# A change to a kernel

A Trainium2 kernel in Tile. Each change is traced through the code before it is run; then its result is given, and at the end why.

## The inputs

From the reference program:

~~~python
D_MODEL = 1024
BATCH = 1
SEQ = 128
DEPTH = 2
DEC_BATCH = 1
DEC_SEQ = 512
PAST_LEN = 256
GRID_W = 64
N_MIXERS = 2
N_NA_LAYERS = (DEPTH + 1) // 2
N_SSM_LAYERS = DEPTH // 2
NA_HEADS = 16
HEAD_DIM = D_MODEL // NA_HEADS
ATTN_SCALE = HEAD_DIM ** -0.5
WIN_R = 8
WIN_C = 16
Q_BLOCK_C = 16
KEY_BLOCK_C = 2 * WIN_C
ATTN_Q_BLOCK = 128
SSM_GROUP = 16
SSM_GROUPS = D_MODEL // SSM_GROUP
SSM_STATE = 64
N_DIR = 2
D_FF = -(-8 * D_MODEL // (3 * 256)) * 256
N_MOD = 6
EPS = 1e-6
kernel_name = "hybrid_natten_s5_diffusion_step"
~~~

The reference program's inputs, by name, type and shape:

~~~text
x_prompt: float32 [1, 128, 1024]
x_sample: float32 [1, 512, 1024]
cache_k: float32 [1, 1, 256, 16, 64]
cache_v: float32 [1, 1, 256, 16, 64]
state_ssm_re: float32 [1, 1, 2, 64, 64]
state_ssm_im: float32 [1, 1, 2, 64, 64]
c: float32 [1, 1024]
c_ctx: float32 [1024]
norm_mix: float32 [2, 1024]
norm_ffn: float32 [2, 1024]
ada_w: float32 [2, 1024, 6144]
ada_b: float32 [2, 6144]
na_w_qkv: float32 [1, 1024, 3072]
na_w_o: float32 [1, 1024, 1024]
na_q_gain: float32 [1, 64]
na_k_gain: float32 [1, 64]
na_rpb: float32 [1, 16, 15, 31]
ssm_lambda_re: float32 [1, 2, 64, 64]
ssm_lambda_im: float32 [1, 2, 64, 64]
ssm_log_step: float32 [1, 2, 64]
ssm_b_re: float32 [1, 2, 64, 64, 16]
ssm_b_im: float32 [1, 2, 64, 64, 16]
ssm_c_re: float32 [1, 2, 64, 16, 64]
ssm_c_im: float32 [1, 2, 64, 16, 64]
ssm_d: float32 [1, 1024]
ssm_w_glu: float32 [1, 1024, 2048]
ffn_w1: float32 [2, 1024, 2816]
ffn_w3: float32 [2, 1024, 2816]
ffn_w2: float32 [2, 2816, 1024]
~~~

## The kernel

This version passes the check below. Parts that the changes do not touch are left out, as marked.

~~~python
import math
from contextlib import ExitStack
import numpy as np
import concourse.bass as bass
import concourse.tile as tile
from concourse import mybir
from concourse.masks import make_identity
F32 = mybir.dt.float32
F32R = mybir.dt.float32r
BF16 = mybir.dt.bfloat16
F16 = mybir.dt.float16
I32 = mybir.dt.int32
AF = mybir.ActivationFunctionType
ALU = mybir.AluOpType
AX = mybir.AxisListType
PSUM = bass.MemoryType.PSUM
DRAM = bass.MemoryType.DRAM
P = 128
D = 1024
KT = D // P
NTOK = 640
HALF = 320
NCTX = 128
HEADS = 16
HD = 64
NPAIR = HEADS // 2
PAST = 256
DFF = 2816
FT = DFF // P
EPS = 1e-6
NEG = -1.0e30
GROUPS = 64
GC = 16
TC = 8
GT = P // GC
NST = 64
NCOL = 81
WROW = 82
NPW = 9
LC = 16
LL = 64
MAGIC = 12582912.0
INV2PI = 1.0 / (2.0 * math.pi)
PI_A = 6.28125
PI_B = float(np.float32(np.uint32(int(np.float32(2 * math.pi - 6.28125).view(np.uint32)) & 0xFFFFF000).view(np.float32)))
PI_C = float(np.float32(2 * math.pi - PI_A - PI_B))
# ... lines 47 to 49 left out
FF_CHUNKS = (8, 8, 6)
BW = 2 * 648 + 16
NP = 96
SH, SC, GA = 0, 1, 2
KEY0 = (0, 64, 192, 256)
VT = {-1: (0,), 0: (1, 2), 1: (5, 6), 2: (6, 7), 3: (3, 4)}
BTYPE = (0, 1, 1, 2)
def tail_order(n, tail=4):
    r = [(m, h) for m in range(n - tail) for h in range(2)]
    return r + [(m, h) for h in range(2) for m in range(n - tail, n)]
def head_order(n, head=2):
    return [(m, h) for h in range(2) for m in range(head)] + [(m, h) for m in range(head, n) for h in range(2)]
def psplit(ap):
    v = ap.rearrange("p (t j) -> p t j", j=LC + LL)
    return ((0, v[:, :, 0:LC]), (1, v[:, :, LC:]))
class Kernel:
    def __init__(self, tc, a, o, dbg=None, stop=None):
        self.tc, self.nc, self.a, self.o, self.dbg, self.stop = tc, tc.nc, a, o, dbg or {}, stop
    def load_w(self, src, nk):
        nc = self.nc
        raw = self.wraw.tile([P, KT, P], F32, tag="wraw", name="wraw")
        nc.sync.dma_start(raw[:, :nk, :], src)
        pool, tag = self.wsets[self.wi % len(self.wsets)]
        self.wi += 1
        wh = pool.tile([P, KT, P], F32R, tag="wh" + tag, name="wh")
        wl = pool.tile([P, KT, P], F32R, tag="wl" + tag, name="wl")
        nc.scalar.activation(wh[:, :nk, :], raw[:, :nk, :], AF.Copy)
        nc.vector.tensor_tensor(wl[:, :nk, :], raw[:, :nk, :], wh[:, :nk, :], op=ALU.subtract)
        return wh, wl
    def wpool(self, es, name, raw, sets):
        self.wraw = es.enter_context(self.tc.tile_pool(name=name + "r", bufs=raw, side="right", reuse_waits="tile"))
        p = es.enter_context(self.tc.tile_pool(name=name, bufs=1, side="right", reuse_waits="tile"))
        self.wsets = [(p, f"{name}{i}") for i in range(sets)]
        self.wi = 0
    def htiles(self, raw=False):
        tiles = [[self.hp.tile([P, 4 * 648], F32R, tag=tag, name=tag) for _ in range(2)] for tag in ("hh", "hl")]
        parts = [[t[k // 4][:, (k % 4) * 648 : (k % 4) * 648 + NTOK] for k in range(KT)] for t in tiles]
        return (parts, tiles) if raw else parts
    def btiles(self, n):
        parts = []
        for _ in range(2):
            t = [self.bp.tile([P, BW], F32R, tag="b", name="bt") for _ in range((n + 1) // 2)]
            parts.append([t[k // 2][:, (k % 2) * 648 : (k % 2) * 648 + NTOK] for k in range(n)])
        return parts
    def linear(self, ps, w, h, nk, c0, n):
        nc = self.nc
        i = 0
        for k in range(nk):
            for x, y in ((0, 0), (0, 1), (1, 0)):
                nc.tensor.matmul(ps, w[x][:, k, :], h[y][k][:, c0 : c0 + n], start=(i == 0), stop=(i == 3 * nk - 1))
                i += 1
    def rstd(self, pool, ms, n, dim, mult=None):
        nc = self.nc
        r0 = pool.tile([P, n], F32, tag="rs_a", name="rs_a", bufs=1)
        nc.scalar.activation(r0, ms, AF.Abs_reciprocal_sqrt, bias=self.eps, scale=1.0 / dim)
        t = pool.tile([P, n], F32, tag="rs_b", name="rs_b", bufs=1)
# ... lines 106 to 113 left out
    def ada(self, layer, which, fts):
        nc = self.nc
        for ft in fts:
            raw = self.adap.tile([P, D], F32, tag="adaw", name="adaw")
            nc.sync.dma_start(raw, self.a["ada"][layer, which * KT + ft])
            for cond in range(2):
                junk = self.adap.tile([P, D], BF16, tag="adaj", name="adaj", bufs=1)
                nc.vector.scalar_tensor_tensor(
                    junk, raw, 1.0, self.cs[:, cond, :], op0=ALU.mult, op1=ALU.mult,
                    accum_out=self.macc[:, layer, which, ft, cond : cond + 1],
                )
            b = self.adab[:, layer, which, ft : ft + 1]
            dst = self.mod[:, layer, which, ft, :]
            src = self.macc[:, layer, which, ft, :]
            if which in (1, 4):
                gn = self.normg[:, layer, which // 3, ft : ft + 1]
                nc.vector.tensor_scalar(dst, src, b, 1.0, op0=ALU.add, op1=ALU.add)
                nc.vector.tensor_scalar(dst, dst, gn, None, op0=ALU.mult)
            else:
                nc.vector.tensor_scalar(dst, src, b, None, op0=ALU.add)
    def modcol(self, layer, which, ft, cond):
        return self.mod[:, layer, which, ft, cond : cond + 1]
    def sumsq_add(self, acc, x, first):
        nc = self.nc
        if first:
            nc.scalar.activation(acc, x, AF.Square)
        else:
            s = self.npool.tile([P, HALF], F32, tag="xr", name="sq", bufs=4)
            nc.scalar.activation(s, x, AF.Square)
            nc.vector.tensor_tensor(acc, acc, s, op=ALU.add)
    def modulate(self, x, rs, layer, sub, k, segs):
        nc = self.nc
        t = self.npool.tile([P, HALF], F32, tag="xr", name="xr", bufs=4)
        nc.vector.tensor_tensor(t, x, rs, op=ALU.mult)
        for c, ti in segs(t):
            nc.vector.tensor_scalar(
                ti, ti, self.modcol(layer, 3 * sub + SC, k, c), self.modcol(layer, 3 * sub + SH, k, c),
                op0=ALU.mult, op1=ALU.add,
            )
        return t
    def split(self, hi, lo, x):
        self.nc.scalar.activation(hi, x, AF.Copy)
        self.nc.vector.tensor_tensor(lo, x, hi, op=ALU.subtract)
    def norm_ms(self, acc):
        ms = self.aux.tile([P, HALF], F32, tag="aux", name="ms")
        self.nc.tensor.matmul(ms, self.ones, acc, start=True, stop=True)
        return ms
    def norm_split(self, half, ms, xsrc, hh, hl, layer, sub, segs):
        c0 = half * HALF
        rs = self.rstd(self.npool, ms, HALF, float(D))
        for k in range(KT):
            h = self.modulate(xsrc(k, c0), rs, layer, sub, k, segs)
            self.split(hh[k][:, c0 : c0 + HALF], hl[k][:, c0 : c0 + HALF], h)
    def residual(self, x, m, c0, ps, gate_which, layer):
        nc = self.nc
        xs = x[:, m, c0 : c0 + HALF]
        for (c, xi), (_, pi) in zip(psplit(xs), psplit(ps)):
            nc.vector.scalar_tensor_tensor(xi, pi, self.modcol(layer, gate_which, m, c), xi, op0=ALU.mult, op1=ALU.add)
    def move(self, dst, src):
        self.nc.sync.dma_start(dst.bitcast(F32), src.bitcast(F32))
    def dump(self, name, ap):
        if name in self.dbg:
            self.nc.sync.dma_start(self.dbg[name], ap)
    def run(self):
        tc, nc, a = self.tc, self.nc, self.a
        with ExitStack() as es:
            pool = lambda name, bufs=1, **kw: es.enter_context(tc.tile_pool(name=name, bufs=bufs, **kw))
# ... lines 181 to 183 left out
            self.ident = cp.tile([P, P], F32, name="ident")
            make_identity(nc, self.ident)
            self.ones = cp.tile([P, P], F32, name="ones")
            nc.gpsimd.memset(self.ones, 1.0)
            self.eps = cp.tile([P, 1], F32, name="eps")
            nc.gpsimd.memset(self.eps, EPS)
            self.halfpi = cp.tile([P, 1], F32, name="halfpi")
            nc.gpsimd.memset(self.halfpi, math.pi / 2)
            x0 = self.xp.tile([P, KT, NTOK], F32, tag="x", name="x0")
            self.cs = cp.tile([P, 2, D], F32, name="cs")
            self.adab = cp.tile([P, 2, 6, KT], F32, name="adab")
            nc.sync.dma_start(self.adab, a["ada_b"])
            self.normg = cp.tile([P, 2, 2, KT], F32, name="normg")
            nc.sync.dma_start(self.normg, a["norms"])
            self.macc = cp.tile([P, 2, 6, KT, 2], F32, name="macc")
            self.mod = cp.tile([P, 2, 6, KT, 2], F32, name="mod")
            self.lt = cp.tile([P, 7, GROUPS], F32, name="lt")
            self.e16 = cp.tile([P, 2, GROUPS], F32, name="e16")
            with ExitStack() as l0:
                self.adap = l0.enter_context(tc.tile_pool(name="adap", bufs=2, side="right"))
                self.wpool(l0, "w0", 2, 4)
                ot = self.attention_layer(x0)
            with ExitStack() as l0:
                self.adap = l0.enter_context(tc.tile_pool(name="adapf", bufs=1, side="right", reuse_waits="tile"))
                self.wpool(l0, "wf", 2, 4)
                self.accp, self.bp = pool("accp", 2, reuse_waits="tile"), pool("bp", 8, reuse_waits="tile")
                self.npool = l0.enter_context(tc.tile_pool(name="npool", bufs=2, side="right", reuse_waits="tile"))
                self.sp = l0.enter_context(tc.tile_pool(name="sp", bufs=1, side="right", reuse_waits="tile"))
                with tc.tile_pool(name="mmo", bufs=7, space=PSUM) as self.mm:
# ... lines 213 to 221 left out
            with ExitStack() as l1:
                self.adap = l1.enter_context(tc.tile_pool(name="adap1", bufs=2))
                self.npool = l1.enter_context(tc.tile_pool(name="npool1", bufs=2))
                self.wpool(l1, "w1", 3, 5)
                with tc.tile_pool(name="mmg", bufs=7, space=PSUM) as self.mm:
# ... lines 227 to 232 left out
    def attention_layer(self, x0):
        tc, nc, a = self.tc, self.nc, self.a
        with ExitStack() as es:
            pool = lambda name, bufs=1, **kw: es.enter_context(tc.tile_pool(name=name, bufs=bufs, **kw))
# ... lines 237 to 241 left out
            self.gain = self.ap.tile([P, P], F32, name="gain", bufs=1)
            self.gcol = self.ap.tile([P, 2], F32, name="gcol", bufs=1)
            self.mhalf = self.ap.tile([P, 8], F32, name="mhalf", bufs=1)
# ... lines 245 to 249 left out
            self.jobs = iter(jobs)
            self.jw, self.jqk, self.jv = [], {}, {}
            self.start(x0)
            ot = self.xp.tile([P, NPAIR, NTOK], F32, tag="x", name="ot")
            self.job()
            for hp in range(NPAIR):
                self.attend(hp, ot)
                if hp < NPAIR - 1:
                    self.job()
                    if hp % 2:
                        self.job()
                if hp == 1:
                    self.ssm_lambda(self.ap)
                for wh in (GA, 4, 3):
                    self.ada(0, wh, (hp,))
            self.dump("ot", ot)
            return ot
    def start(self, x0):
        nc, a = self.nc, self.a
        h = self.h
        ct = self.ap.tile([P, KT, 2], F32, name="condt", bufs=1)
        nc.sync.dma_start(ct, a["cond_t"])
        cr = self.ap.tile([1, 2 * D], F32, tag="vp", name="condr", bufs=3)
# ... lines 273 to 279 left out
        for i in range(4):
            ps = self.psT.tile([P, 512], F32, tag="pt", name="csps")
            nc.tensor.matmul(ps, self.ones[0:1, :], cr[:, i * 512 : (i + 1) * 512], start=True, stop=True)
            nc.scalar.activation(self.cs.rearrange("p c d -> p (c d)")[:, i * 512 : (i + 1) * 512], ps, AF.Silu)
        ms = [self.psS.tile([P, 512], F32, tag="s", name="ms") for _ in range(2)]
        for k in range(KT):
            sq = self.ap.tile([P, 2, NTOK], F32, tag="qkl", name="sq0")[:, 0, :]
# ... lines 287 to 290 left out
        sh = [self.mm.tile([P, 512], F32, tag="mm", name="shps") for _ in range(2)]
        for k in range(KT):
            raw = self.ap.tile([P, D], F32, tag="vp", name="adas", bufs=3)
# ... lines 294 to 297 left out
        row = self.ap.tile([P, 2, 512], F32, tag="qkl", name="shrow")[:2]
        tp = self.psT.tile([P, 512], F32, tag="pt", name="shT")
# ... lines 300 to 307 left out
        rs = self.ap.tile([P, 2, NTOK], F32, tag="qkh", name="rs0")
# ... lines 309 to 318 left out
        (kind, i), w = self.jw.pop(0)
        self.jqk[0] = [self.ap.tile([P, 2, NTOK], F32R, tag=tag, name=tag) for tag in ("qkh", "qkl")]
        ps = [self.mm.tile([P, 512], F32, tag="mm", name="qkps") for _ in range(3)]
        ps += [self.psS.tile([P, 512], F32, tag="s", name="qkps") for _ in range(2)]
# ... lines 323 to 334 left out
        for t in range(5):
            self.qk_store(n.pop(0), t, 1, 0)
            if t < 3:
                n.append(self.qk_norm(ps[t + 2][:, :256], 1))
    def fetch(self):
        job = next(self.jobs, None)
        if job is None:
            return
        src = self.a["w_qk" if job[0] == "qk" else "w_v"][job[1]]
        w = [self.load_w(src[i], KT) for i in range(2)]
        v = lambda ap: ap.rearrange("p a b -> p (a b)").rearrange("p (k n) -> p k n", n=256)
        self.jw.append((job, [[v(w[i][part]) for i in range(2)] for part in range(2)]))
    def token_matmuls(self, ps, t, w, k):
        for i, (x, y) in enumerate(((0, 0), (0, 1), (1, 0))):
            self.nc.tensor.matmul(
                ps, self.h[x][k][:, t * P : (t + 1) * P], w[y][k // 4][:, k % 4, :],
                start=(k == 0 and i == 0), stop=(k == KT - 1 and i == 2),
            )
    def job(self):
        self.fetch()
        (kind, i), w = self.jw.pop(0)
        if kind == "qk":
            self.jqk[i] = [self.ap.tile([P, 2, NTOK], F32R, tag=tag, name=tag) for tag in ("qkh", "qkl")]
        else:
            for pr in range(2):
                self.jv[2 * i + pr] = self.ap.tile([P, 3, 10, P], BF16, tag="vp", name="vp", bufs=3)
        pend = None
        for t0, n in ((0, 2), (2, 2), (4, 1)):
            ps = self.mm.tile([P, 512], F32, tag="mm", name="qkps")
            for t in range(t0, t0 + n):
                for k in range(KT):
                    self.token_matmuls(ps[:, (t - t0) * 256 : (t - t0 + 1) * 256], t, w, k)
                if t == t0 + n - 1:
                    if kind == "qk":
                        y = self.qk_norm(ps[:, : n * 256], n)
                    else:
                        self.v_split(i, ps[:, : n * 256].rearrange("p (t h d) -> p t h d", h=2, d=P), t0, n)
            if kind == "qk":
                if pend:
                    self.qk_store(*pend)
                pend = (y, t0, n, i)
        if kind == "qk":
            self.qk_store(*pend)
        else:
            for pr in range(2):
                self.v_rest(2 * i + pr)
    def qk_norm(self, ps, n):
        nc = self.nc
        v = lambda ap: ap.rearrange("p (t d) -> p t d", d=HD)
        g = 4 * n
        w = g * HD
        sq = self.ap.tile([P, 512], F32, tag="nn", name="sqn", bufs=2)[:, :w]
        nc.scalar.activation(sq, ps, AF.Square)
        ss = self.ap.tile([P, 8], F32, tag="ss", name="ss", bufs=4)[:, :g]
        nc.vector.tensor_reduce(ss, v(sq), axis=AX.X, op=ALU.add)
        nc.gpsimd.tensor_scalar(ss, ss, 1.0 / HD, EPS, op0=ALU.mult, op1=ALU.add)
        nc.gpsimd.tensor_tensor(ss, ss, self.mhalf[:, :g], op=ALU.pow)
        y = self.ap.tile([P, 512], F32, tag="yn", name="yn", bufs=2)[:, :w]
        nc.vector.tensor_tensor(v(y), v(ps), ss.unsqueeze(2).broadcast_to([P, g, HD]), op=ALU.mult)
        return y
    def qk_store(self, y, t0, n, hp):
        nc = self.nc
        if t0 == 0:
            kn = self.ap.tile([P, P], F32, tag="kn", name="kn", bufs=1)
            nc.gpsimd.tensor_tensor(kn, y[:, P : 2 * P], self.gain, op=ALU.mult)
            nc.sync.dma_start(self.o["new_k"][:, hp * P : (hp + 1) * P], kn)
        tq = self.psT.tile([P, 512], F32, tag="pt", name="tq")
        for i in range(2):
            for t in range(n):
                nc.tensor.transpose(tq[:, (i * n + t) * P : (i * n + t + 1) * P], y[:, (2 * t + i) * P : (2 * t + i + 1) * P], self.ident)
        for i in range(2):
            hi, lo = (d[:, i, t0 * P : (t0 + n) * P] for d in self.jqk[hp])
            src, g = tq[:, i * n * P : (i + 1) * n * P], self.gcol[:, i : i + 1]
            nc.scalar.activation(hi, src, AF.Copy, scale=g)
            nc.vector.scalar_tensor_tensor(lo, src, g, hi, op0=ALU.mult, op1=ALU.subtract)
    def v_parts(self, dst, src):
        nc = self.nc
        rr = self.ap.tile([P, 2, P], F32, tag="rr", name="rr")[:, : src.shape[1], :]
        nc.scalar.activation(dst(0), src, AF.Copy)
        nc.vector.tensor_tensor(rr, src, dst(0), op=ALU.subtract)
        nc.scalar.activation(dst(1), rr, AF.Copy)
        nc.vector.tensor_tensor(dst(2), rr, dst(1), op=ALU.subtract)
    def v_split(self, c, ps, t0, n):
        nc = self.nc
        if t0 == 0:
            y = self.ap.tile([P, 2 * P], F32, tag="rr", name="vnew")
            nc.scalar.activation(y, ps[:, 0].rearrange("p h d -> p (h d)"), AF.Copy)
            nc.sync.dma_start(self.o["new_v"][:, c * 2 * P : (c + 1) * 2 * P], y)
        for pr in range(2):
            vp = self.jv[2 * c + pr]
            self.v_parts(lambda i: vp[:, i, t0 : t0 + n, :], ps[:, :, pr, :])
    def v_rest(self, hp):
        nc, vp = self.nc, self.jv[hp]
        nc.vector.tensor_copy(vp[:HD, :, 5:8, :], vp[HD:, :, 1:4, :])
        nc.vector.tensor_copy(vp[HD:, :, 5:8, :], vp[:HD, :, 2:5, :])
        cv = self.ap.tile([P, 2, P], F32, tag="ck", name="cv", bufs=1)
        nc.sync.dma_start(cv, self.a["cache_v"][hp])
        self.v_parts(lambda i: vp[:, i, 8:10, :], cv)
    def attend(self, hp, ot):
        nc, a = self.nc, self.a
        ck = self.ap.tile([P, PAST], F32, tag="ck", name="ck", bufs=1)
        nc.sync.dma_start(ck, a["cache_k"][hp])
        c = [self.ap.tile([P, PAST], F32R, tag=tag, name=tag) for tag in ("ch", "cl")]
        nc.scalar.activation(c[0], ck, AF.Copy, scale=-1.0)
        nc.vector.scalar_tensor_tensor(c[1], ck, -1.0, c[0], op0=ALU.mult, op1=ALU.subtract)
        bm = [None, None]
        for j in range(2):
            bm[j] = self.ap.tile([P, 3, PAST], F32, tag="bm", name="bm")
            nc.sync.dma_start(bm[j], a["bias"][2 * hp + j])
        for b in range(-1, 4):
            qc = NCTX * (b + 1)
            otok = self.ap.tile([P, P], F32, tag="otok", name="otok")
            po = self.aux.tile([P, 512], F32, tag="aux", name="po")
            for j in range(2):
                self.unit(hp, c, j, b, qc, bm[j], po, otok)
            pt = po[:, 256 : 256 + P]
            nc.tensor.transpose(pt, otok, self.ident)
            if b < 0:
                dst = ot[:, hp, :].rearrange("p (t j) -> p t j", t=TC)[:, :, 0:LC]
                src = pt.rearrange("p (j t) -> p t j", t=TC)
                nc.scalar.activation(dst, src, AF.Copy)
            else:
                for g in range(2):
                    dst = ot[:, hp, :].rearrange("p (c j) -> p c j", c=TC)[:, :, LC:].rearrange("p c (r g) -> p c r g", g=8)[:, :, :, 2 * b + g]
                    src = pt[:, g * 64 : (g + 1) * 64].rearrange("p (r c) -> p c r", c=8)
                    nc.scalar.activation(dst, src, AF.Copy)
    def unit(self, hp, c, j, b, qc, bm, po, otok):
        nc = self.nc
        rows = slice(j * HD, (j + 1) * HD)
        qk, vp = self.jqk[hp], self.jv[hp]
        s = self.psS.tile([P, 512], F32, tag="s", name="s")
        p = self.ap.tile([P, 512], F32, tag="p", name="p")
        sm = self.ap.tile([P, 8], F32, tag="sm", name="sm", bufs=4)
        three = ((0, 0), (0, 1), (1, 0))
        n, kc = (P, 0) if b < 0 else (PAST, NCTX + KEY0[b])
        for i, (x, y) in enumerate(three):
            nc.tensor.matmul(s[:, :n], qk[x][rows, 0, qc : qc + P], qk[y][rows, 1, kc : kc + n], start=(i == 0), stop=(i == 2))
        if b < 0:
            nc.vector.tensor_reduce(sm[:, 0:1], s[:, :n], axis=AX.X, op=ALU.max, negate=True)
            nc.scalar.activation(p[:, :n], s[:, :n], AF.Exp, bias=sm[:, 0:1], accum_out=sm[:, 1:2])
        else:
            n = 2 * PAST
            for i, (x, y) in enumerate(three):
                nc.tensor.matmul(s[:, PAST:], qk[x][rows, 0, qc : qc + P], c[y][rows, :], start=(i == 0), stop=(i == 2))
            nc.vector.tensor_reduce(sm[:, 3:4], s[:, PAST:], axis=AX.X, op=ALU.min)
            nc.vector.tensor_tensor_reduce(
                s[:, :PAST], s[:, :PAST], bm[:, BTYPE[b], :], -1.0, sm[:, 3:4], op0=ALU.add, op1=ALU.min, accum_out=sm[:, 0:1]
            )
            nc.scalar.activation(p, s, AF.Exp, bias=sm[:, 0:1], scale=-1.0, accum_out=sm[:, 1:2])
        nc.vector.reciprocal(sm[:, 2:3], sm[:, 1:2])
        pt = self.psT.tile([P, 512], F32, tag="pt", name="pt")
        nt = n // P
        for i in range(nt):
            nc.tensor.transpose(pt[:, i * P : (i + 1) * P], p[:, i * P : (i + 1) * P], self.ident)
        ph = self.ap.tile([P, 512], F16, tag="ph", name="ph")
        pl = self.ap.tile([P, 512], F16, tag="pl", name="pl")
        nc.scalar.activation(ph[:, :n], pt[:, :n], AF.Copy)
        nc.vector.tensor_tensor(pl[:, :n], pt[:, :n], ph[:, :n], op=ALU.subtract)
        vt = VT[b] + ((8, 9) if b >= 0 else ())
        o = po[:, j * HD : (j + 1) * HD]
        i = 0
        for t, v in enumerate(vt):
            for x, part in ((ph, 0), (ph, 1), (ph, 2), (pl, 0), (pl, 1)):
                nc.tensor.matmul(
                    o, x[:, t * P : (t + 1) * P], vp[:, part, v, j * HD : (j + 1) * HD],
                    start=(i == 0), stop=(i == 5 * nt - 1),
                )
                i += 1
        nc.scalar.activation(otok[:, j * HD : (j + 1) * HD], o, AF.Copy, scale=sm[:, 2:3])
    def attention_out(self, ot):
        nc, a = self.nc, self.a
        o = self.htiles()
        for k in range(KT):
            self.split(o[0][k], o[1][k], ot[:, k, :])
        x = self.xp.tile([P, KT, NTOK], F32, tag="x", name="x1")
        self.x = x
        for k in range(0, KT, 2):
            nc.sync.dma_start(x[:, k : k + 2, :], a["x_new"][:, k : k + 2, :])
        self.acc = [self.accp.tile([P, HALF], F32, tag="acc", name="acc") for _ in range(2)]
        w = {}
        for m, half in tail_order(KT):
            if m not in w:
                w[m] = self.load_w(a["w_o"][m], KT)
            c0 = half * HALF
            ps = self.mm.tile([P, HALF], F32, tag="mm", name="mmps")
            self.linear(ps, w[m], o, KT, c0, HALF)
            self.residual(x, m, c0, ps, GA, 0)
            self.sumsq_add(self.acc[half], x[:, m, c0 : c0 + HALF], m == 0)
        self.dump("x1", x)
    def ffn(self, layer):
        tc = self.tc
        with tc.tile_pool(name="mmf", bufs=6, space=PSUM) as self.mm, \
                tc.tile_pool(name="auxf", bufs=2, space=PSUM) as self.aux:
            self.ffn_body(layer)
    def ffn_body(self, layer):
        nc, a, x = self.nc, self.a, self.x
        h = self.btiles(KT)
        acc, self.acc = self.acc, [self.accp.tile([P, HALF], F32, tag="acc", name="acc") for _ in range(2 * (1 - layer))]
        for half in range(2):
# ... lines 534 to 538 left out
        for ci, nf in enumerate(FF_CHUNKS):
# ... lines 540 to 542 left out
            for f, half in head_order(nf, 2 if ci == 0 else 0):
# ... lines 544 to 546 left out
                p1 = self.mm.tile([P, HALF], F32, tag="mm", name="p1")
                p3 = self.mm.tile([P, HALF], F32, tag="mm", name="p3")
                self.linear(p1, w[f][0], h, KT, c0, HALF)
                self.linear(p3, w[f][1], h, KT, c0, HALF)
                s = self.npool.tile([P, HALF], F32, tag="xr", name="silu", bufs=4)
# ... lines 552 to 560 left out
            for m, half in tail_order(KT, 4 if last else 0):
# ... lines 562 to 564 left out
                ps = self.mm.tile([P, HALF], F32, tag="mm", name="p2")
# ... lines 566 to 575 left out
        for _ in self.bg:
            pass
    def cmul(self, e, outr, outi, ar, ai, br, bi, tmp, neg=False):
        e.tensor_tensor(outr, ar, br, op=ALU.mult)
        e.tensor_tensor(tmp, ai, bi, op=ALU.mult)
        e.tensor_tensor(outr, outr, tmp, op=ALU.subtract)
        e.tensor_tensor(outi, ar, bi, op=ALU.mult)
        e.tensor_tensor(tmp, ai, br, op=ALU.mult)
        e.tensor_tensor(outi, outi, tmp, op=ALU.add)
    def trig_arg(self, out, th, t):
        e = self.nc.vector
        e.tensor_scalar(t, th, INV2PI, MAGIC, op0=ALU.mult, op1=ALU.add)
        e.tensor_scalar(t, t, -MAGIC, None, op0=ALU.add)
        for i, c in enumerate((PI_A, PI_B, PI_C)):
            e.scalar_tensor_tensor(out, t, -c, out if i else th, op0=ALU.mult, op1=ALU.add)
        e.tensor_scalar(out, out, PI32, -PI32, op0=ALU.min, op1=ALU.max)
# ... lines 592 to 604 left out
    def ssm_lambda(self, pool):
        nc, e = self.nc, self.nc.vector
        lam = pool.tile([P, 12, GROUPS], F32, name="lam", bufs=1)
        nc.sync.dma_start(lam[:, 0:3], self.a["ssm_lam"])
        lre, lim, step, th, mag, t, r, r8, u = (lam[:, i] for i in range(9))
        ib = lam[:, 9].bitcast(I32)
        are, aim, fre, fim, m8, c8, s8 = (self.lt[:, i] for i in range(7))
        self.exp(step, step, t, r, ib)
        e.tensor_tensor(th, lim, step, op=ALU.mult)
        e.tensor_tensor(mag, lre, step, op=ALU.mult)
        e.tensor_scalar(u, mag, float(TC), None, op0=ALU.mult)
        self.exp(m8, u, t, r, ib)
        self.exp(mag, mag, t, r, ib)
        self.trig_arg(r, th, t)
        e.tensor_scalar(th, th, float(TC), None, op0=ALU.mult)
        self.trig_arg(r8, th, t)
        nc.scalar.activation(aim, r, AF.Sin)
        nc.scalar.activation(s8, r8, AF.Sin)
        nc.scalar.activation(t, r, AF.Abs)
        nc.scalar.activation(u, r8, AF.Abs)
        nc.scalar.activation(are, t, AF.Sin, bias=self.halfpi, scale=-1.0)
        nc.scalar.activation(c8, u, AF.Sin, bias=self.halfpi, scale=-1.0)
        e.tensor_tensor(are, are, mag, op=ALU.mult)
        e.tensor_tensor(aim, aim, mag, op=ALU.mult)
        v, w = lam[:, 10], lam[:, 11]
        e.tensor_tensor(v, lre, lre, op=ALU.mult)
        e.tensor_tensor(w, lim, lim, op=ALU.mult)
        e.tensor_tensor(v, v, w, op=ALU.add)
        e.reciprocal(v, v)
        e.tensor_scalar(u, are, -1.0, None, op0=ALU.add)
        e.tensor_tensor(fre, u, lre, op=ALU.mult)
        e.tensor_tensor(t, aim, lim, op=ALU.mult)
        e.tensor_tensor(fre, fre, t, op=ALU.add)
        e.tensor_tensor(fre, fre, v, op=ALU.mult)
        e.tensor_tensor(fim, aim, lre, op=ALU.mult)
        e.tensor_tensor(t, u, lim, op=ALU.mult)
        e.tensor_tensor(fim, fim, t, op=ALU.subtract)
        e.tensor_tensor(fim, fim, v, op=ALU.mult)
    def ssm_prep(self):
        nc, a = self.nc, self.a
        sp, e = self.sp, nc.vector
        G, L = GROUPS, 2 * NST
        are, aim, fre, fim, _, c8, s8 = (self.lt[:, i] for i in range(7))
        qd = self.dp.tile([2 * KT, TC, 2, 4, L], F32, name="qd")
        ch = sp.tile([P, 5, G], F32, tag="tmp", name="chain")
        t = ch[:, 4]
        v, n = (fre, fim), (ch[:, 0], ch[:, 1])
        for k in range(TC):
            ps = self.aux.tile([P, 512], F32, tag="aux", name="zT")
            for i in range(2):
                nc.tensor.transpose(ps[:G, i * L : (i + 1) * L], v[i], self.ident)
            z = sp.tile([G, 2, L], F32, tag="qb", name="zk")
# ... lines 657 to 665 left out
        pt = sp.tile([P, 2, NPW, G], F32, name="ptab")
        ch = sp.tile([P, 5, G], F32, tag="tmp", name="chain")
# ... lines 668 to 681 left out
        self.bbp = sp.tile([P, 2, GT // 2, 3, GC], F32, name="bbp")
        nc.gpsimd.memset(self.bbp.rearrange("p i g k c -> p (i g k c)"), 0.0)
        dcol = sp.tile([48, G], F32, name="dcol")
        nc.sync.dma_start(dcol[32:48], a["ssm_d"])
        yield
        self.bd = self.dp.tile([KT, P, 2, GT, L], F32, name="bd")
        self.cd = self.dp.tile([KT, 2, P, 2, GT // 2, P], F32, name="cd")
        self.md = self.dp.tile([KT, 2, P, GT // 2, P], F32, name="md")
        self.ed = self.dp.tile([KT, P, 2, GT, NCOL], F32, name="ed")
# ... lines 691 to 705 left out
    def rotations(self, g0, c8, s8):
        nc, sp = self.nc, self.sp
        et = sp.tile([P, 2, GT, LL + 1 + NCOL], F32, tag="A", name="etab")
# ... lines 709 to 714 left out
        while n < LL:
            tmp = sp.tile([P, GT, 32], F32, tag="etmp", name="etmp")[:, :, :n]
# ... lines 717 to 721 left out
    def store_rotations(self, ct, et):
        nc = self.nc
        g0 = ct * GT
        en, ex = et[:, :, :, : LL + 1], et[:, :, :, LL + 1 :]
        e = nc.gpsimd
        for i in range(2):
            e.tensor_copy(ex[:NST, i, :, 0 : LC + 1], en[:NST, i, :, 1 : LC + 2])
            e.tensor_copy(ex[:NST, i, :, LC + 1 :], en[:NST, i, :, 1:])
            e.tensor_copy(ex[NST:, i, :, 0 : LC + 1], en[NST:, i, :, LC::-1])
            e.tensor_copy(ex[NST:, i, :, LC + 1 :], en[NST:, i, :, LL:0:-1])
            e.tensor_copy(self.e16[:, i, g0 : g0 + GT], en[:, i, :, LC])
        e.dma_start(self.ed[ct].rearrange("p i g c -> p (i g) c"), ex.rearrange("p i g c -> p (i g) c"))
    def input_matrices(self, ct, h, qd):
        nc, a, sp = self.nc, self.a, self.sp
        n = 8 * NST
        qb = sp.tile([P, 2, 2, n], F32, tag="qb", name="qb")
        nc.sync.dma_start(qb[:, 0].rearrange("p i x -> p (i x)"), qd[2 * ct + h].rearrange("t i g l -> t (i g l)").unsqueeze(1).broadcast_to([TC, GC, 2 * n]))
        nc.sync.dma_start(qb[:, 1].rearrange("p i x -> p (i x)"), a["ssm_bc"][2 * ct + h].unsqueeze(0).broadcast_to([TC, GC, 2 * n]))
        o = sp.tile([P, 2, n], F32, tag="o", name="bout")
        tmp = sp.tile([P, n], F32, tag="tmp", name="btmp")
        self.cmul(nc.vector, o[:, 0, :], o[:, 1, :], qb[:, 0, 0, :], qb[:, 0, 1, :], qb[:, 1, 0, :], qb[:, 1, 1, :], tmp)
        nc.sync.dma_start(self.bd[ct, :, :, 4 * h : 4 * h + 4, :].rearrange("p i g l -> p i (g l)"), o)
    def chunk_outputs(self, ct, h, pt, fe):
# ... lines 745 to 747 left out
        cb = sp.tile([P, 2, 2, n, GC], F32, tag="cb", name="cb")
        nc.sync.dma_start(cb.rearrange("p a i g c -> p (a i g c)"), a["ssm_cb"][2 * ct + h])
        co = sp.tile([P, 2, n, NPW, GC], F32, tag="co", name="co")
        tmp = sp.tile([P, n, NPW, GC], F32, tag="tmp", name="ctmp")
# ... lines 752 to 761 left out
        tmp = sp.tile([P, n, GC], F32, tag="tmp", name="bbt")
# ... lines 763 to 768 left out
    def chunk_response(self, ct, h, c, dcol):
# ... lines 770 to 773 left out
        dm = sp.tile([48, n, GC], F32, tag="dm", name="dm")
# ... lines 775 to 778 left out
        td = self.dp.tile([GC, n, (2 * TC - 1) * GC], F32, tag="td", name="td", bufs=2)
        kk = sp.tile([48, n, NPW * GC], F32, tag="o", name="kk")
        for j in range(0, n, 2):
            ps = self.aux.tile([P, 512], F32, tag="aux", name="kkps")
# ... lines 783 to 797 left out
    def ssm_layer(self):
        tc, nc, a, x = self.tc, self.nc, self.a, self.x
        NW = GT * WROW
        NX = GT * NCOL
        with ExitStack() as es:
            pool = lambda name, bufs=1, **kw: es.enter_context(tc.tile_pool(name=name, bufs=bufs, **kw))
# ... lines 804 to 807 left out
            tiles = [[self.bp.tile([P, BW], F32, tag="b", name=name) for _ in range(KT // 2)] for name in ("u", "uu")]
# ... lines 809 to 813 left out
            for half in range(2):
# ... lines 815 to 817 left out
                for k in range(KT):
                    t = self.npool.tile([P, HALF], F32, tag="xr", name="xr", bufs=1)
# ... lines 820 to 830 left out
            s0 = rp.tile([P, 2, GROUPS], F32, name="s0")
            nc.sync.dma_start(s0, a["ssm_s0"])
            fin = rp.tile([P, 2, GROUPS], F32, name="fin")
            dmask = rp.tile([P, WROW], F32, name="dmask")
# ... lines 835 to 837 left out
            wt = [[rp.tile([P, NW + 1], F32, name=f"w{i}{j}") for j in range(2)] for i in range(2)]
            xt = [rp.tile([P, NX + 16], F32, name=f"x{i}") for i in range(2)]
# ... lines 840 to 843 left out
            dc = rp.tile([P, NW + 1], F32, name="dec")
            nc.gpsimd.memset(dc[:, NW:], 0.0)
            z, zt = self.htiles(True)
            for ct in range(KT):
                g0 = ct * GT
                bt = mp.tile([P, 2, GT, 2 * NST], F32, tag="bt", name="bt", bufs=2)
                nc.sync.dma_start(bt, self.bd[ct])
                et = mp.tile([P, 2, NX], F32, tag="et", name="et", bufs=2)
                nc.sync.dma_start(et, self.ed[ct].rearrange("p i g c -> p i (g c)"))
                cm = mp.tile([P, 2, 2, GT // 2, P], F32, tag="cm", name="cm")
                nc.sync.dma_start(cm.rearrange("p h i g j -> p h (i g j)"), self.cd[ct].rearrange("h p i g j -> p h (i g j)"))
                mt = mp.tile([P, GT, P], F32, tag="mt", name="mt")
# ... lines 856 to 861 left out
                for i in range(2):
                    s = psa.tile([P, 2, 512], F32, tag=f"s{i}", name="sps")
# ... lines 864 to 871 left out
                for i in range(2):
                    t1 = mp.tile([P, NX], F32, tag="t1", name="t1", bufs=2)
                    t2 = mp.tile([P, NX], F32, tag="t2", name="t2", bufs=2)
# ... lines 875 to 878 left out
                for i in range(2):
                    nc.scalar.activation(w[i][:NST, LC + 1 : NW : WROW], s0[:NST, i, g0 : g0 + GT], AF.Copy)
                    nc.scalar.activation(w[i][NST:, WROW : NW + 1 : WROW], s0[NST:, i, g0 : g0 + GT], AF.Copy)
                    v = mp.tile([P, NW + 1], F32, tag=f"v{i}", name="v")
# ... lines 883 to 887 left out
                for i in range(2):
                    t1 = mp.tile([P, NX], F32, tag="t1", name="t1", bufs=2)
# ... lines 890 to 893 left out
                y = psa.tile([P, 2, 512], F32, tag="y", name="y")
# ... lines 895 to 899 left out
                if ct % 2 == 0:
                    zg = mp.tile([P, GT, 2, LC + LL], F32, tag="zg", name="zg")
# ... lines 902 to 905 left out
                if ct % 2:
                    zc = mp.tile([P, TC, 2, LC + LL], F32, tag="zc", name="zc")
# ... lines 908 to 912 left out
            fo = mp.tile([P, 2, GROUPS], F32, tag="t1", name="fo", bufs=2)
            ft = mp.tile([P, GROUPS], F32, tag="t2", name="ft", bufs=2)
# ... lines 915 to 918 left out
    def glu(self, z):
        nc, a, x = self.nc, self.a, self.x
        self.acc = [self.accp.tile([P, HALF], F32, tag="acc", name="acc") for _ in range(2)]
        self.ada(1, GA, range(KT))
        w = {}
        for m, half in tail_order(KT, 2):
# ... lines 925 to 927 left out
            pv = self.mm.tile([P, HALF], F32, tag="mm", name="pv")
            pg = self.mm.tile([P, HALF], F32, tag="mm", name="pg")
            self.linear(pg, w[m][1], z, KT, c0, HALF)
            self.linear(pv, w[m][0], z, KT, c0, HALF)
            s = self.npool.tile([P, HALF], F32, tag="xr", name="sig", bufs=4)
# ... lines 933 to 939 left out
def perm_features():
    p = np.arange(D).reshape(KT, GT, GC)
    return np.ascontiguousarray(p.transpose(0, 2, 1)).reshape(-1)
def perm_layer0():
    s = np.arange(512).reshape(8, 8, 8).transpose(1, 0, 2).reshape(-1)
    return np.concatenate([np.arange(128), 128 + s])
def perm_layer1():
    p = np.arange(128).reshape(LC, TC)
    s = 128 + np.arange(512).reshape(LL, TC)
    return np.concatenate([p, s], 0).T.reshape(-1)
def bias_index():
    idx = np.full((3, 2, 8, 8, 4, 8, 8), 15 * 31, np.int64)
    for kind, blk in enumerate((0, 1, 3)):
        col0 = min(max(blk * 16 - 8, 0), 32)
        g2, r, c, kg, kr, kc = np.meshgrid(*[np.arange(n) for n in (2, 8, 8, 4, 8, 8)], indexing="ij")
        qcol = blk * 16 + g2 * 8 + c
        kcol = col0 + kg * 8 + kc
        rel = kcol - np.clip(qcol - 8, 0, 48)
        ok = (rel >= 0) & (rel < 16)
        dc = np.clip(kcol - qcol, -15, 15)
        idx[kind] = np.where(ok, (kr - r + 7) * 31 + dc + 15, 15 * 31)
    return idx.reshape(3, 128, 256).transpose(1, 0, 2)
def wtiles(w, n_in, n_out):
    return np.ascontiguousarray(w.reshape(n_in, P, n_out, P).transpose(2, 1, 0, 3))
def layout(i):
# ... lines 965 to 977 left out
    r["qkgain"] = np.stack([np.tile(i["na_q_gain"][0], 2), np.tile(i["na_k_gain"][0], 2)], 1)
    r["kgain"] = np.tile(i["na_k_gain"][0], 2)[None]
# ... lines 980 to 983 left out
    ck = i["cache_k"][0, 0].transpose(1, 2, 0)
# ... lines 985 to 1000 left out
    cl = np.stack([c.transpose(0, 1, 4, 2, 3), b.transpose(0, 1, 3, 2, 4)])
# ... lines 1002 to 1006 left out
OUTS = {
# ... lines 1008 to 1013 left out
def kernel(**inputs):
# ... lines 1015 to 1017 left out
    arrays, ins, outs = {}, {}, {}
    for name, v in layout({k: np.asarray(v) for k, v in inputs.items()}).items():
        arrays[f"in_{name}"] = v
        ins[name] = nc.dram_tensor(f"in_{name}", v.shape, mybir.dt.from_np(v.dtype), kind="ExternalInput").ap()
    for name, shape in OUTS.items():
        outs[name] = nc.dram_tensor(f"out_{name}", shape, F32, kind="ExternalOutput").ap()
# ... lines 1024 to 1035 left out
~~~

## The check

Each version is built for the chip and then run in the instruction-level simulator with its race detector on. The run must end, and the outputs must be finite and agree with the reference within bounds. A version can fail by a data race, a semaphore race, a deadlock, NaN or inf, wrong values, a read of memory that it has not written, or a refusal by the build. The simulator fills memory that was never written with NaN and refuses most reads of bytes that still belong to an earlier tile. Tile gives a tile its slot at its first write; tiles of one tag take their slots in the order in which the code first writes them, while other ready work may be reordered; a deadlock over slots is found when the kernel is built.

## Change 1, to the kernel above

~~~diff
--- before.py
+++ after.py
@@ -54,6 +54,7 @@
 KEY0 = (0, 64, 192, 256)
 VT = {-1: (0,), 0: (1, 2), 1: (5, 6), 2: (6, 7), 3: (3, 4)}
 BTYPE = (0, 1, 1, 2)
+JOB = 40
 def tail_order(n, tail=4):
     r = [(m, h) for m in range(n - tail) for h in range(2)]
     return r + [(m, h) for h in range(2) for m in range(n - tail, n)]
@@ -251,17 +252,40 @@
             self.jw, self.jqk, self.jv = [], {}, {}
             self.start(x0)
             ot = self.xp.tile([P, NPAIR, NTOK], F32, tag="x", name="ot")
-            self.job()
+            fill = self.projections(len(jobs) - 1)
+            ada = iter([(wh, ft) for ft in range(KT) for wh in (GA, 4, 3)])
+            units = [(hp, b, j) for hp in range(NPAIR) for b in range(-1, 4) for j in range(2)]
+            n = len(units)
+            goal = [0]
             for hp in range(NPAIR):
-                self.attend(hp, ot)
-                if hp < NPAIR - 1:
-                    self.job()
-                    if hp % 2:
-                        self.job()
-                if hp == 1:
-                    self.ssm_lambda(self.ap)
-                for wh in (GA, 4, 3):
-                    self.ada(0, wh, (hp,))
+                rate = JOB * (1 + hp % 2) // 8
+                goal += [goal[-1] + rate * min(i + 1, 8) for i in range(10)]
+            at, st = -JOB, {}
+            with tc.manual_schedule(engines={nc.tensor.engine}):
+                for i in range(-2, n + 1):
+                    to = -JOB // 2 * (i == -2) if i < 0 else goal[min(i + 1, len(goal) - 1)]
+                    if i + 2 < n:
+                        st[i + 2] = self.scores(*units[i + 2])
+                    if i > 0 and units[i - 1][2]:
+                        self.turn(st[i - 1], ot)
+                    half = at + (to - at) // 2
+                    while at < half:
+                        next(fill, None)
+                        at += 1
+                    if 0 <= i + 1 < n:
+                        self.weigh(st[i + 1])
+                    while at < to:
+                        next(fill, None)
+                        at += 1
+                    if 0 <= i < n:
+                        self.values(st[i], st.get(i - 1))
+                    if i % 5 in (0, 2, 4) and i >= 0:
+                        w = next(ada, None)
+                        if w:
+                            with tc.issue_after(self.mark.ins):
+                                self.ada(0, w[0], (w[1],))
+                    if i == 20:
+                        self.ssm_lambda(self.ap)
             self.dump("ot", ot)
             return ot
     def start(self, x0):
@@ -350,34 +374,34 @@
                 ps, self.h[x][k][:, t * P : (t + 1) * P], w[y][k // 4][:, k % 4, :],
                 start=(k == 0 and i == 0), stop=(k == KT - 1 and i == 2),
             )
-    def job(self):
-        self.fetch()
-        (kind, i), w = self.jw.pop(0)
-        if kind == "qk":
-            self.jqk[i] = [self.ap.tile([P, 2, NTOK], F32R, tag=tag, name=tag) for tag in ("qkh", "qkl")]
-        else:
-            for pr in range(2):
-                self.jv[2 * i + pr] = self.ap.tile([P, 3, 10, P], BF16, tag="vp", name="vp", bufs=3)
-        pend = None
-        for t0, n in ((0, 2), (2, 2), (4, 1)):
-            ps = self.mm.tile([P, 512], F32, tag="mm", name="qkps")
-            for t in range(t0, t0 + n):
-                for k in range(KT):
-                    self.token_matmuls(ps[:, (t - t0) * 256 : (t - t0 + 1) * 256], t, w, k)
-                if t == t0 + n - 1:
-                    if kind == "qk":
-                        y = self.qk_norm(ps[:, : n * 256], n)
-                    else:
-                        self.v_split(i, ps[:, : n * 256].rearrange("p (t h d) -> p t h d", h=2, d=P), t0, n)
+    def projections(self, n):
+        late = []
+        for _ in range(n):
+            self.fetch()
+            (kind, i), w = self.jw.pop(0)
             if kind == "qk":
-                if pend:
-                    self.qk_store(*pend)
-                pend = (y, t0, n, i)
-        if kind == "qk":
-            self.qk_store(*pend)
-        else:
-            for pr in range(2):
-                self.v_rest(2 * i + pr)
+                self.jqk[i] = [self.ap.tile([P, 2, NTOK], F32R, tag=tag, name=tag) for tag in ("qkh", "qkl")]
+            else:
+                for pr in range(2):
+                    self.jv[2 * i + pr] = self.ap.tile([P, 3, 10, P], BF16, tag="vp", name="vp", bufs=3)
+            for t0, n in ((0, 2), (2, 2), (4, 1)):
+                ps = self.mm.tile([P, 512], F32, tag="mm", name="qkps")
+                for t in range(t0, t0 + n):
+                    for k in range(KT):
+                        self.token_matmuls(ps[:, (t - t0) * 256 : (t - t0 + 1) * 256], t, w, k)
+                        yield
+                    if late:
+                        self.qk_store(*late.pop())
+                if kind == "qk":
+                    late.append((self.qk_norm(ps[:, : n * 256], n), t0, n, i))
+                else:
+                    self.v_split(i, ps[:, : n * 256].rearrange("p (t h d) -> p t h d", h=2, d=P), t0, n)
+            if kind == "v":
+                for pr in range(2):
+                    self.v_rest(2 * i + pr)
+        for _ in range(8):
+            yield
+        self.qk_store(*late.pop())
     def qk_norm(self, ps, n):
         nc = self.nc
         v = lambda ap: ap.rearrange("p (t d) -> p t d", d=HD)
@@ -430,77 +454,83 @@
         cv = self.ap.tile([P, 2, P], F32, tag="ck", name="cv", bufs=1)
         nc.sync.dma_start(cv, self.a["cache_v"][hp])
         self.v_parts(lambda i: vp[:, i, 8:10, :], cv)
-    def attend(self, hp, ot):
+    def scores(self, hp, b, j):
         nc, a = self.nc, self.a
-        ck = self.ap.tile([P, PAST], F32, tag="ck", name="ck", bufs=1)
-        nc.sync.dma_start(ck, a["cache_k"][hp])
-        c = [self.ap.tile([P, PAST], F32R, tag=tag, name=tag) for tag in ("ch", "cl")]
-        nc.scalar.activation(c[0], ck, AF.Copy, scale=-1.0)
-        nc.vector.scalar_tensor_tensor(c[1], ck, -1.0, c[0], op0=ALU.mult, op1=ALU.subtract)
-        bm = [None, None]
-        for j in range(2):
-            bm[j] = self.ap.tile([P, 3, PAST], F32, tag="bm", name="bm")
-            nc.sync.dma_start(bm[j], a["bias"][2 * hp + j])
-        for b in range(-1, 4):
-            qc = NCTX * (b + 1)
-            otok = self.ap.tile([P, P], F32, tag="otok", name="otok")
-            po = self.aux.tile([P, 512], F32, tag="aux", name="po")
-            for j in range(2):
-                self.unit(hp, c, j, b, qc, bm[j], po, otok)
-            pt = po[:, 256 : 256 + P]
-            nc.tensor.transpose(pt, otok, self.ident)
-            if b < 0:
-                dst = ot[:, hp, :].rearrange("p (t j) -> p t j", t=TC)[:, :, 0:LC]
-                src = pt.rearrange("p (j t) -> p t j", t=TC)
-                nc.scalar.activation(dst, src, AF.Copy)
-            else:
-                for g in range(2):
-                    dst = ot[:, hp, :].rearrange("p (c j) -> p c j", c=TC)[:, :, LC:].rearrange("p c (r g) -> p c r g", g=8)[:, :, :, 2 * b + g]
-                    src = pt[:, g * 64 : (g + 1) * 64].rearrange("p (r c) -> p c r", c=8)
-                    nc.scalar.activation(dst, src, AF.Copy)
-    def unit(self, hp, c, j, b, qc, bm, po, otok):
-        nc = self.nc
+        if b < 0 and j == 0:
+            ck = self.ap.tile([P, PAST], F32, tag="ck", name="ck", bufs=1)
+            nc.sync.dma_start(ck, a["cache_k"][hp])
+            c = [self.ap.tile([P, PAST], F32R, tag=tag, name=tag) for tag in ("ch", "cl")]
+            nc.scalar.activation(c[0], ck, AF.Copy, scale=-1.0)
+            nc.vector.scalar_tensor_tensor(c[1], ck, -1.0, c[0], op0=ALU.mult, op1=ALU.subtract)
+            bm = [self.ap.tile([P, 3, PAST], F32, tag="bm", name="bm") for _ in range(2)]
+            for i in range(2):
+                nc.sync.dma_start(bm[i], a["bias"][2 * hp + i])
+            self.pair = c, bm
+        c, bm = self.pair
         rows = slice(j * HD, (j + 1) * HD)
-        qk, vp = self.jqk[hp], self.jv[hp]
+        qk, qc = self.jqk[hp], NCTX * (b + 1)
         s = self.psS.tile([P, 512], F32, tag="s", name="s")
         p = self.ap.tile([P, 512], F32, tag="p", name="p")
         sm = self.ap.tile([P, 8], F32, tag="sm", name="sm", bufs=4)
         three = ((0, 0), (0, 1), (1, 0))
         n, kc = (P, 0) if b < 0 else (PAST, NCTX + KEY0[b])
+        if b >= 0:
+            for i, (x, y) in enumerate(three):
+                nc.tensor.matmul(s[:, PAST:], qk[x][rows, 0, qc : qc + P], c[y][rows, :], start=(i == 0), stop=(i == 2))
         for i, (x, y) in enumerate(three):
             nc.tensor.matmul(s[:, :n], qk[x][rows, 0, qc : qc + P], qk[y][rows, 1, kc : kc + n], start=(i == 0), stop=(i == 2))
         if b < 0:
-            nc.vector.tensor_reduce(sm[:, 0:1], s[:, :n], axis=AX.X, op=ALU.max, negate=True)
+            self.mark = nc.vector.tensor_reduce(sm[:, 0:1], s[:, :n], axis=AX.X, op=ALU.max, negate=True)
             nc.scalar.activation(p[:, :n], s[:, :n], AF.Exp, bias=sm[:, 0:1], accum_out=sm[:, 1:2])
         else:
             n = 2 * PAST
-            for i, (x, y) in enumerate(three):
-                nc.tensor.matmul(s[:, PAST:], qk[x][rows, 0, qc : qc + P], c[y][rows, :], start=(i == 0), stop=(i == 2))
-            nc.vector.tensor_reduce(sm[:, 3:4], s[:, PAST:], axis=AX.X, op=ALU.min)
+            self.mark = nc.vector.tensor_reduce(sm[:, 3:4], s[:, PAST:], axis=AX.X, op=ALU.min)
             nc.vector.tensor_tensor_reduce(
-                s[:, :PAST], s[:, :PAST], bm[:, BTYPE[b], :], -1.0, sm[:, 3:4], op0=ALU.add, op1=ALU.min, accum_out=sm[:, 0:1]
+                s[:, :PAST], s[:, :PAST], bm[j][:, BTYPE[b], :], -1.0, sm[:, 3:4], op0=ALU.add, op1=ALU.min, accum_out=sm[:, 0:1]
             )
             nc.scalar.activation(p, s, AF.Exp, bias=sm[:, 0:1], scale=-1.0, accum_out=sm[:, 1:2])
         nc.vector.reciprocal(sm[:, 2:3], sm[:, 1:2])
+        return {"hp": hp, "b": b, "j": j, "n": n, "p": p, "sm": sm}
+    def weigh(self, u):
+        nc, n, p = self.nc, u["n"], u["p"]
         pt = self.psT.tile([P, 512], F32, tag="pt", name="pt")
-        nt = n // P
-        for i in range(nt):
+        for i in range(n // P):
             nc.tensor.transpose(pt[:, i * P : (i + 1) * P], p[:, i * P : (i + 1) * P], self.ident)
-        ph = self.ap.tile([P, 512], F16, tag="ph", name="ph")
-        pl = self.ap.tile([P, 512], F16, tag="pl", name="pl")
+        u["w"] = ph, pl = [self.ap.tile([P, 512], F16, tag=tag, name=tag) for tag in ("ph", "pl")]
         nc.scalar.activation(ph[:, :n], pt[:, :n], AF.Copy)
         nc.vector.tensor_tensor(pl[:, :n], pt[:, :n], ph[:, :n], op=ALU.subtract)
+    def values(self, u, before):
+        nc, j, b, vp = self.nc, u["j"], u["b"], self.jv[u["hp"]]
+        if j == 0:
+            u["otok"] = self.ap.tile([P, P], F32, tag="otok", name="otok")
+            u["po"] = self.aux.tile([P, 512], F32, tag="aux", name="po")
+        else:
+            u["otok"], u["po"] = before["otok"], before["po"]
+        ph, pl = u["w"]
         vt = VT[b] + ((8, 9) if b >= 0 else ())
-        o = po[:, j * HD : (j + 1) * HD]
+        o = u["po"][:, j * HD : (j + 1) * HD]
         i = 0
         for t, v in enumerate(vt):
             for x, part in ((ph, 0), (ph, 1), (ph, 2), (pl, 0), (pl, 1)):
                 nc.tensor.matmul(
                     o, x[:, t * P : (t + 1) * P], vp[:, part, v, j * HD : (j + 1) * HD],
-                    start=(i == 0), stop=(i == 5 * nt - 1),
+                    start=(i == 0), stop=(i == 5 * len(vt) - 1),
                 )
                 i += 1
-        nc.scalar.activation(otok[:, j * HD : (j + 1) * HD], o, AF.Copy, scale=sm[:, 2:3])
+        nc.scalar.activation(u["otok"][:, j * HD : (j + 1) * HD], o, AF.Copy, scale=u["sm"][:, 2:3])
+    def turn(self, u, ot):
+        nc, hp, b = self.nc, u["hp"], u["b"]
+        pt = u["po"][:, 256 : 256 + P]
+        nc.tensor.transpose(pt, u["otok"], self.ident)
+        if b < 0:
+            dst = ot[:, hp, :].rearrange("p (t j) -> p t j", t=TC)[:, :, 0:LC]
+            src = pt.rearrange("p (j t) -> p t j", t=TC)
+            nc.scalar.activation(dst, src, AF.Copy)
+        else:
+            for g in range(2):
+                dst = ot[:, hp, :].rearrange("p (c j) -> p c j", c=TC)[:, :, LC:].rearrange("p c (r g) -> p c r g", g=8)[:, :, :, 2 * b + g]
+                src = pt[:, g * 64 : (g + 1) * 64].rearrange("p (r c) -> p c r", c=8)
+                nc.scalar.activation(dst, src, AF.Copy)
     def attention_out(self, ot):
         nc, a = self.nc, self.a
         o = self.htiles()
@@ -604,7 +634,7 @@
         e.scalar_tensor_tensor(out, t, 1.0, i.bitcast(F32), op0=ALU.add, op1=ALU.mult)
     def ssm_lambda(self, pool):
         nc, e = self.nc, self.nc.vector
-        lam = pool.tile([P, 12, GROUPS], F32, name="lam", bufs=1)
+        lam = pool.tile([P, 12, GROUPS], F32, tag="bm", name="lam")
         nc.sync.dma_start(lam[:, 0:3], self.a["ssm_lam"])
         lre, lim, step, th, mag, t, r, r8, u = (lam[:, i] for i in range(9))
         ib = lam[:, 9].bitcast(I32)
~~~

### Trace

1. Hunks in order.
- `JOB = 40`: 5 token tiles × `KT` 8 yields per job.
- `attention_layer`: a loop over 80 units, i from -2 to 80, pins TensorE order with `manual_schedule`. It interleaves `scores`, `turn`, `fill`, `weigh`, `values` and `ada`, and calls `ssm_lambda` at i == 20.
- `job` becomes the generator `projections`. `qk_store` is delayed through `late`. Tags include qkh, qkl, vp (3), mm, yn (2), pt, rr, ck (1).
- `attend` and `unit` become `scores`, `weigh`, `values`, `turn`. Tags: ck, ch, cl, bm, s, p, sm (4), pt, ph, pl, otok, aux. The cache matmul now comes first in `s`.
- `lam` moves to tag "bm".

2. Left out: the pool `bufs` of `ap`, `mm`, `psS`, `psT`, `aux`, and the `jobs` list (lines 237 to 249). The old call pattern gives 1 + 7 + 3 = 11 jobs after `start`: v0, qk1, qk2, v1, qk3, qk4, v2, qk5, qk6, v3, qk7, up to the order inside a pair. With qk0 that makes 12, which matches `len(jobs) - 1` = 11. Yields: 440 + 8.

3. Pacing. The rate is 5 for even hp and 10 for odd hp. `goal[-1]` is read before the list is extended, so `goal[10hp+i+1]` = base + rate·min(i+1, 8). Ends: goal[10]=40, [20]=120, [30]=160, [40]=240, [50]=280, [60]=360, [70]=400, [80]=480. Calls run from at=-40 to 480, 520 in all. That exceeds 448, so the generator finishes and the rest return None.

4. Code after a yield runs on the next call.
- i=-2: to=-20. i=-1: to=0. After 40 calls v0's last matmul is traced, but `v_split(4,1)` and `v_rest` are not.
- i=0: to=goal[1]=5, half=2. Call 41 traces them before `values(st[0])`, which reads `vp` index 0.
- Indices 8 and 9 are first read at i=2, after that call.

5. Does `scores` for pair hp+1 read `jqk` before the last store is traced? Job 2 (qk1) fills at 0..40. At i=7, to=goal[8]=40. At i=8, goal[9]=40, so there is no fill. `scores(units[10])` (hp=1, b=-1) is traced at i=8 and reads only columns 0:128.
- Group (0,2) is normed at call 17 of the job and stored after t=2, at call 25: written in time.
- Group (2,2) is normed at call 33. Its store follows t=4's eighth yield, so it runs on call 41 of the job, the first call with at ≥ 40.
- Group (4,1) is stored after the next job's t=0, 8 calls later, on the step from at=48 to 49.

6. Next fills. At i=9, to=goal[10]=40: none. At i=10, to=goal[11]=50. The order inside i=10 is `scores(units[12])` first, then the fill. `units[10]`, `[11]` are b=-1 of hp=1, and `units[12]` is (1, 0, 0). It reads `qk[x][rows, 0, qc : qc + P]` with qc=128, columns 128:256, written in time. It also reads `qk[y][rows, 1, kc : kc + n]` with kc=128+0 and n=256, columns 128:384. Columns 256:384 are token tile 2, in group (2,2).

7. Is group (2,2) stored by then? Recount job qk1, with `late` empty on entry.
- Calls 1-8: t=0. Call 9: `late` empty, then t=1 through call 16.
- Call 17: `late` empty, norm(0,2) appended, t=2 begins.
- Call 25: `qk_store(0,2)`, t=3 begins.
- Call 33: `late` empty, norm(2,2) appended, t=4 begins.
- Call 40 is the last yield of t=4. `if late: self.qk_store(*late.pop())` runs on call 41.

The offset needs the same care. v0 took calls at=-40..-1, with its 40th yield ending at at=0. qk1's call 1 takes at 0→1 and call 40 takes 39→40. Call 41 therefore falls in i=10, after `scores(units[12])`. Step 5 stands.

8. Is i=10 the right index? `st[i + 2] = self.scores(*units[i + 2])`. Per hp there are 10 units: indices 10 and 11 are b=-1, index 12 is b=0, j=0, traced at i=10. `to = goal[min(i + 1, ...)]` gives goal[10] at i=9. goal[10] is the entry hp=0, i=9: 5·min(10,8)=40. So `at` is 40 on entry to i=10, and the store of columns 256:512 of `jqk[1]` is not yet traced when the matmul reading 128:384 is.

9. Could the job order close this? If job 2 were not qk1, the old loop could not have run `attend(1)` after two jobs: `attend(0)` needs jv[0] from the first job, and `attend(1)` needs `jqk[1]`, which only the single job after hp=0 can give. The old code fixes qk1 as the second job. `start` pops the qk0 job itself and sets `jqk[0]`.

10. What does the read meet? The tile `jqk[1]` has its slot, since columns 0:256 were written at call 25. Columns 256:384 of row `[:, 1]` are unwritten under this tile. Tile derives dependencies from trace order, so this read has no writer, and the later `qk_store` becomes a write after it. The slot is either fresh or was held earlier by a qkh/qkl tile of `start` (`sq0`, `shrow`, `rs0`). `sq0` is allocated eight times on qkl and wrote only `[:, 0, :]`. `rs0` on qkh is `[P, 2, NTOK]`, with its writes left out. Either way the matmul reads bytes never written or still owned by an earlier tile. The fault is in every schedule.

11. Remaining places.
- The two groups in `s` each use `start=True` in one bank, one after the other. The Trainium skill, "PSUM — Partial Sum Buffer", states that a first matmul clears bits over the bank and leaves data. The cache group is complete before the second starts, and matmuls complete in program order, so the cache scores survive.
- `po`: the j=0 group is read into `otok` before the transpose, and `turn(st[i-1])` precedes the next allocation in `values(st[i])`, so one aux slot suffices.
- `lam` is 12·64·4 = 3072 B, equal to `bm` at 3·256·4. At i=20 both bm tiles of hp=2 are live through `scores` at i=27. With two slots `lam` is granted after unit 28's score, and hp=3's bm[1] follows its release. With TensorE pinned this may close a cycle. The VectorE work of `ssm_lambda` needs nothing from TensorE, so no cycle shows.
- Tag ck has one slot: `ck` and `cv` are each consumed by ScalarE and VectorE straight after their loads.
- qkh: qk2 stores begin at call 25 of job 3, about at=65 (i=12), after hp=0's scores end at i=7. If v1 comes first they are later still. Job 4 of an even pair, such as qk3, starts at 120 after hp=1's scores end at i=17.
- vp: v1 takes the third slot and needs jv[0] freed at i=9, which comes first. Weight slots free as each job's matmuls finish.
- `tc.manual_schedule` is a new call. The verdict does not rest on how it behaves.

12. Weighing. A slot deadlock at build is possible through pool sizes that are left out, but no cycle was found in the printed lines. The read of `jqk[1][:, 1, 256:384]` at i=10, before `qk_store` of group (2,2), is certain. It repeats for each later pair: hp=2 at i=20 with at=120 if its qk job ends there, and hp=3 at i=30. The forecast is a refused read of unwritten or earlier-tile bytes in the score matmul of unit 12.

Verdict before the run: it reads memory that it has not written, or goes out of bounds (chance of passing: 3 in 100).

### Result

The version read memory that it had not written, or went out of bounds.

~~~text
RuntimeError: Attempt to read data for sbuf tensor qkh_818 (id: 138) accessed memory that's potentially conflicting with
  - rs0_252 (line 332, 
~~~

## Trying a fix

Steps 7 to 10 found this. `qkh_818` is `jqk[1]`'s high part; `rs0_252`, line 332, is its slot's earlier tile from `start`; the message is cut there. The filler must run one call ahead at every pair's start, so its starting count is lowered by one.

~~~diff
--- before.py
+++ after.py
@@ -261,5 +261,5 @@
                 rate = JOB * (1 + hp % 2) // 8
                 goal += [goal[-1] + rate * min(i + 1, 8) for i in range(10)]
-            at, st = -JOB, {}
+            at, st = -JOB - 1, {}
             with tc.manual_schedule(engines={nc.tensor.engine}):
                 for i in range(-2, n + 1):
~~~

At `at` = 40, 81 calls are traced, so group (2,2) is stored before unit 12 is scored. The same lead covers units 22, 32 and so on to 72. Group (4,1) follows in the step whose fill passes 48, before unit 16. There are 521 calls, still over 448. No tile is added. The build had passed, so a slot deadlock is a small risk; faults in left-out pool sizes or a later race weigh more. Chance of passing: 84 in 100.

The patched version passed the check.

The run confirms that call 41 of qk1 now precedes unit 12; it was not run on a chip. The patch cures the order and gives up one filler call of later interleaving. Its lead is one call, so a changed rate could bring the fault back. "at every pair's start" is too wide: pairs 2, 4 and 6 need it only if their v job comes first, which rests on the left-out `jobs`. Speed was not timed.

## Why change 1 failed

The rule comes from the code: what follows a `yield` in `projections` is traced on the next `next(fill, None)`, so a job's forty calls do not cover its last stores. Before the change `job` traced all its stores, the final `self.qk_store(*pend)` included, before `attend` of that pair read them.

A chip would be harmed too (not run): the matmul precedes the store and would use stale bytes as keys.

The trace in hindsight. Steps 7 and 8 decided it.

Step 12, "repeats for each later pair", is wider than the printed lines bear. It holds for units 32, 52 and 72, where the lone qk job has just ended. Units 22, 42 and 62 meet it only if the v job comes first inside the two-job pairs (not run). Step 11, "Job 4 of an even pair, such as qk3": qk3 is job 5 by the count of step 2. Step 11 also has both `bm` tiles of hp=2 live through i=27; the first is last read by unit 28, scored at i=26, and only the second lasts to unit 29 at i=27.

The message settles step 10: the earlier owner is `rs0`. The patched version keeps `lam` on tag "bm" and passes, so the slot cycle weighed in steps 11 and 12 does not exist there. Steps 2 and 9 inferred the left-out `jobs` list; step 11 assumed left-out `bufs`.

To carry over. When a producer becomes a generator paced by a call count, count the call on which each delayed store after the last `yield` is traced. Compare it with the iteration where a look-ahead consumer first reads those columns.
